# A change to a kernel

A Trainium2 kernel in raw Bass. Each change is traced through the code before it is run; then its result is given, and at the end why.

## The inputs

From the reference program:

~~~python
D_MODEL = 1024
BATCH = 1
SEQ = 512
DEPTH = 2
GRID_W = 64
D_GROUP = 256
N_GROUPS = 4
D_MIX = N_GROUPS * D_GROUP
HEAD_DIM = 64
CONV_A_WIDTH = 31
CONV_B_WIDTH = 3
SWA_Q_HEADS = D_GROUP // HEAD_DIM
SWA_KV_HEADS = 2
SWA_WINDOW = 128
SWA_BLOCK = 128
NA_HEADS = D_GROUP // HEAD_DIM
NA_KH_MAX = 8
NA_KW = 16
ROPE_THETA = 10000.0
EPS = 1e-6
NEG_INF = -1e30
SPLIT_SIZES = (
    D_GROUP, D_GROUP, D_GROUP,
    D_GROUP, D_GROUP, D_GROUP, D_GROUP,
    SWA_Q_HEADS * HEAD_DIM, SWA_KV_HEADS * HEAD_DIM,
    SWA_KV_HEADS * HEAD_DIM, D_GROUP,
    NA_HEADS * HEAD_DIM, NA_HEADS * HEAD_DIM,
    NA_HEADS * HEAD_DIM, D_GROUP,
)
D_IN = sum(SPLIT_SIZES)
POOL_GROUPS = 4
POOL_GROUP_DIM = D_MODEL // 16
POOL_WIDTH = POOL_GROUPS * POOL_GROUP_DIM
POOL_WINDOWS = (2, 4, 8, 16)
MLA_HEADS = 8
MLA_NOPE_DIM = D_MODEL // 16
MLA_ROPE_DIM = D_MODEL // 32
MLA_V_DIM = D_MODEL // 16
MLA_Q_RANK = 3 * D_MODEL // 8
MLA_KV_RANK = D_MODEL // 4
Q_BLOCK = 128
LRU_HEADS = 4
def setup_inputs(seed=0):
    out = dict(first_inputs(seed))
    for name, value in second_inputs(seed + 1).items():
        if name != "x":
            out[name + "_2"] = value
    return out
def setup_inputs(seed=0):
    import zlib
    import numpy as np
    out = dict(_drawn_inputs(seed))
    spreads = {}
    factors = {'conv_a_b': 4.096,
     'ln_a_g': 3.239,
     'ln_a_b': 8.0,
     'swa_sink': 8.0,
     'na_rpb': 8.0,
     'g_q_2': 8.0,
     'g_kv_2': 6.788,
     'b_lru_a_2': 48.336,
     'b_lru_x_2': 23.309,
     'b_gate_2': 8.0}
    for name, (base, spread) in spreads.items():
        noise = np.random.default_rng([zlib.crc32(name.encode()), seed]).standard_normal(out[name].shape)
        drawn = base * np.exp(spread * noise) if base else spread * noise
        out[name] = __import__('jax').numpy.asarray(drawn.astype(out[name].dtype))
    for name, factor in factors.items():
        out[name] = (out[name] * factor).astype(out[name].dtype)
    return out
~~~

## The kernel

This version passes the check below. Parts that the changes do not touch are left out, as marked.

~~~python
from contextlib import ExitStack
import numpy as np
import concourse.bass as bass
from concourse import mybir
F32 = mybir.dt.float32
F32R = mybir.dt.float32r
ALU = mybir.AluOpType
ACT = mybir.ActivationFunctionType
P = 128
S = 512
D = 1024
KT = D // P
DEPTH = 2
EPS = 1e-6
# ... lines 15 to 17 left out
CONV_A = 31
PAD_A = CONV_A // 2
POOLPAD = 16
# ... lines 21 to 25 left out
for _k, _w in (("conv_a_w", 2 * CONV_A), ("conv_a_b", 2), ("ln_g", 2), ("ln_b", 2),
# ... lines 27 to 39 left out
class Count:
    def __init__(self, sem, start, segments):
        self.sem, self.start, self.at_, off = sem, start, {}, 0
        for seg, reps, names in segments:
            for k, name in enumerate(names):
                assert (seg, name) not in self.at_, name
                self.at_[seg, name] = (off + k + 1, len(names))
            off += reps * len(names)
        self.total = off
        COUNTS.append(self)
    def at(self, l, name, seg="", i=0):
        k, step = self.at_[seg, name]
        return l * self.total + i * step + (self.start + k)
    def end(self):
        return self.start + DEPTH * self.total
class Own:
    def __init__(self, sem):
        self.sem, self.base, self.n, self.recent, self.outer = sem, 0, 0, [], []
    def step(self):
        self.n += 1
        self.recent.append((self.sem, self.base + self.n))
        return 1
    def reach(self, sem, value):
        self.recent.append((sem, value))
        return 1
    def event(self, count, l, name, seg="", i=0):
        return self.reach(count.sem, count.at(l, name, seg, i))
    def last(self, behind=0):
        return self.recent[max(0, len(self.recent) - 1 - behind)]
    def enter(self, i, per):
        self.outer.append((self.base, self.n, per))
        self.base, self.n = self.base + self.n + i * per, 0
        self.recent = 3 * [(self.sem, self.base)]
    def leave(self, times):
        base, n, per = self.outer.pop()
        assert self.n == per, f"the body counts {self.n}, not {per}"
        self.base, self.n = base, n + times * per
        self.recent = 3 * [(self.sem, self.base + self.n)]
B1_UNITS = ["a0", "a1", "dq", "dk", "dv", "dz", "bc", "bx", "bb", "cq", "ck", "cz", "bz", "az", "o0", "o1", "o2", "o3"]
B1_CHUNKS = [n for u in B1_UNITS for n in (("av" + u[1], "au" + u[1]) if u in ("a0", "a1") else (u + "0", u + "1"))]
# ... lines 80 to 86 stand in the diff
DVE_STEPS_H = 49
DVE_STEPS_M = 7
DVE_STEPS_F = 9
STEPS = 8
# ... lines 91 to 98 stand in the diff
        if i == STEPS:
            out += ["cq0", "cq1", "ck0", "ck1", "cv"]
        if i == 1:
            out.append("dv1")
        out += [f"pt{i}a"] if i < STEPS else [f"pt{i}a", f"pt{i}b"]
        fill = FILL.get(i, "")
        if i == LN_STEP + 4:
            out.append("y" + FILL[i - 1])
        if fill[:2] in ("bz", "az") and i != LN_STEP + 3:
            out.append("y" + fill)
        out.append(f"y{i}")
    return out
def filled(name):
    return [i for i, n in FILL.items() if n == name][0]
def head_names(jj):
    out = [f"k{jj}0", f"k{jj}1", f"q{jj}0", f"v{jj}"]
    for s in range(4):
        out += [f"pt{jj}{s}{b}" for b in ("ab" if s % 2 else "a")]
        if s == 0:
            out.append(f"q{jj}1")
        out.append(f"y{jj}{s}")
    return out
def build(nc, dram):
    COUNTS.clear()
    with ExitStack() as ctx:
        _build(nc, dram, ctx)
def _build(nc, dram, ctx):
    def sem(name):
        return ctx.enter_context(nc.semaphore(name))
    def sb(name, shape, dt=F32, where=ctx):
        return where.enter_context(nc.sbuf_tensor(name, shape, dt))
    def two(name, shape, where=ctx):
        return (sb(name + "_hi", shape, F32R, where), sb(name + "_lo", shape, F32R, where))
    X = sb("X", [P, KT, S])
# ... lines 133 to 135 left out
    W = two("W", [P, 2, 2048])
    PRE = sb("PRE", [P, 2, S])
    TMP = sb("TMP", [P, 2, S])
    ident = sb("ident", [P, P])
    ones = sb("ones", [P, P])
    PR = sb("PR", [P, 2, S])
    SM = sb("SM", [P, 16])
    NR = sb("NR", [P, 8])
    MEAN = sb("MEAN", [P, 8])
    EPA = sb("EPA", [P, 4])
    GX = sb("GX", [P, 2 * KT])
    SPARES = sb("SPARES", [P, 4])
    spare, spare_a, spare_v, EPSC = (SPARES[:, n:n + 1] for n in range(4))
    PARF = sb("PARF", [P, 6 * KT])
    banks = [ctx.enter_context(nc.psum_tensor(f"bank{i}", [P, S], F32)) for i in range(8)]
    G, SC, TB, OB, NB = banks[0:2], banks[2:4], banks[4:6], banks[6], banks[7]
    w_raw = [sem("w_raw0"), sem("w_raw1")]
    w_hi = sem("w_hi")
    w_lo = sem("w_lo")
    consts_in = sem("consts_in")
    gains_in = sem("gains_in")
    x_in = [sem(f"x_in{k}") for k in range(4)]
    start = sem("start")
    par_in = sem("par_in")
    bias_in = [sem("bias_in0"), sem("bias_in1")]
    rope_in = sem("rope_in")
    x_out = sem("x_out")
    ln_in, ln_out, ls_ready = sem("ln_in"), sem("ln_out"), sem("ls_ready")
    ls_abs, ls_exp = sem("ls_abs"), sem("ls_exp")
    act_step, dve_step, pool_step = sem("act_step"), sem("dve_step"), sem("pool_step")
    class Block:
        pass
    b1 = Block()
    b1.done = Count(sem("proj_done1"), 1, [("", 1, B1_CHUNKS)])
    split_names = b1_splits()
    b1.hi = Count(sem("split_hi1"), 0, [("", 1, split_names)])
    b1.lo = Count(sem("split_lo1"), 0, [("", 1, split_names)])
    b1.pre = Count(sem("pre1"), 0, [("", 1, [n for n in split_names if n[0] in "my"
                                              or n in ("cq0", "cq1", "ck0")])])
    freed = [c for c in B1_CHUNKS if c[:2] not in ("dq", "dk", "dv", "bc") and c != "ck1"]
    b1.free = Count(sem("proj_free1"), 1, [("", 1, freed)])
    b1.aux = Count(sem("act_aux1"), 0, [("", 1, ["av0", "av1", "dz0", "dz1", "bc0", "bc1", "cz0", "cz1", "ln0", "ln1",
                                                 "bz0", "bz1", "az0", "az1"])])
    steps = [str(i) for i in range(2 * STEPS)]
    b1.sc = Count(sem("scores1"), 0, [("", 1, steps)])
    b1.red = Count(sem("rowmax1"), 0, [("", 1, steps)])
    b1.ex = Count(sem("exp1"), 0, [("", 1, steps)])
    b1.pn = Count(sem("probs1"), 0, [("", 1, steps)])
    b1.tr = Count(sem("transposed1"), 0, [("", 1, steps)])
    b1.pv = Count(sem("attended1"), 1, [("", 1, steps)])
    norms1 = ["n", "mean", "var"]
    b1.acc = Count(sem("norm_acc1"), 0, [("", 1, norms1)])
    b1.ss = Count(sem("norm_sum1"), 0, [("", 1, norms1)])
    b1.ms = Count(sem("norm_mean1"), 0, [("", 1, ["n"])])
    b1.rt = Count(sem("norm_root1"), 0, [("", 1, ["n", "var"])])
    b1.dg = Count(sem("norm_diag1"), 0, [("", 1, ["n", "var"])])
    b1.bc = Count(sem("norm_spread1"), 0, [("", 1, ["n", "var"])])
    b1.vt = Count(sem("values_rows1"), 0, [("", 1, ["0", "1"])])
    b1.vd = Count(sem("values_done1"), 0, [("", 1, ["0", "1"])])
    b1.layer = Count(sem("layer1"), 1, [("", 1, ["end"])])
    b2 = Block()
    lats = ["kv0", "kv1", "q00", "q01", "q2", "kr"]
    pair_chunks = [f"{n}{jj}{s}" for jj in range(2) for n, s in
                   (("k", 0), ("q", 0), ("q", 1), ("v", 0), ("g", 0), ("g", 1), ("g", 2), ("g", 3))]
    gates = ["t0", "t1"]
    outs = [f"o{m}" for m in range(KT)]
    ups, downs = [f"u{m}" for m in range(KT)], [f"d{m}" for m in range(KT)]
    pools = ["lr0", "lr1", "pl0", "pl1"]
    b2.done = Count(sem("proj_done2"), 1, [("", 1, lats), ("h", 2, pair_chunks), ("mid", 1, pools + gates),
                                            ("m", 3, gates), ("out", 1, outs), ("f0", 1, ups),
                                            ("f", 3, downs + ups), ("f3", 1, downs)])
    mid = ["uc0", "uc1", "pm0", "pm1", "lh0", "lh1", "py0", "py1"]
    norm_tiles = [f"n{k}" for k in range(KT)]
    sp = [("", 1, norm_tiles + ["l0", "l3", "l4", "l1", "l2", "kr"]),
          ("h", 2, head_names(0) + head_names(1)), ("mid", 1, mid),
          ("m", 3, ["b0", "b1"]), ("m3", 1, ["b0", "b1"]),
          ("n2", 1, [f"e{k}" for k in range(KT)]), ("f0", 1, ups), ("f", 3, ups)]
    b2.hi = Count(sem("split_hi2"), 0, sp)
    b2.lo = Count(sem("split_lo2"), 0, sp)
    qnames = [f"q{jj}{a}" for jj in range(2) for a in range(2)]
    b2.pre = Count(sem("pre2"), 0, [("", 1, ["l3", "l4", "kr"]), ("h", 2, qnames), ("mid", 1, mid),
# ... lines 217 to 223 left out
    b2.aux = Count(sem("act_aux2"), 2, [("h", 2, [c for c in pair_chunks if c[0] == "g"]),
# ... lines 225 to 239 left out
    b2.acc = Count(sem("norm_acc2"), 0, [("", 1, norms2)])
# ... lines 241 to 251 left out
    with m1:
# ... lines 253 to 263 left out
        CA = t1("CA", [P, 2, S])
        CBX = t1("CBX", [P, 2 * S + P])
        CB = CBX[:, 0:2 * S].rearrange("p (a n) -> p a n", a=2)
        VT = CBX[:, :].rearrange("p (a n) -> p a n", a=2)
        CX = t1("CX", [P, 2, S + 2])
# ... lines 269 to 271 left out
    with m2:
# ... lines 273 to 292 left out
        with m2b:
            UP = t2("UP", [P, 2, S + POOLPAD], F32, m2b)
# ... lines 295 to 324 left out
    def _(pool):
# ... lines 326 to 335 left out
        with pool.Fori(0, UNITS // 2) as i:
            for s in range(2):
                pool.wait_ge(w_hi, 2 * i + s + 1)
                for kt in range(KT):
                    part = slice(256 * kt, 256 * kt + 256)
                    ins = nc.gpsimd.tensor_tensor(W[1][:, s, part], W_raw[:, s, part],
                                                  W[0][:, s, part].bitcast(F32), ALU.subtract)
                ins.then_inc(w_lo, 1)
# ... lines 344 to 352 left out
    def tiles(src):
        return lambda p, k: src[p][:, k, :]
    def chunk_pairs(s, c, src, kts=range(KT), at=0):
        return [([w_tile(p, s, at + k, c * P, P) for p in range(2)],
                 [src[p][:, kt, :] for p in range(2)]) for k, kt in enumerate(kts)]
    def token_major(pe, out, s, c, src, kts=range(KT), at=0):
        for t in range(4):
            mm = three(pe, out[:, t * P:(t + 1) * P],
                       [([src(p, kt)[:, t * P:(t + 1) * P] for p in range(2)],
# ... lines 362 to 364 left out
    def by_tiles(pe, slot, src, ready, between={}, out=G):
        last = [None, None]
        for kt in range(KT):
# ... lines 368 to 370 left out
            for c in range(2):
                for a, b in ((0, 0), (0, 1), (1, 0)):
                    last[c] = pe.matmul(out[c][:, :], w_tile(a, slot, kt, c * P, P), src[b][:, kt, :],
# ... lines 374 to 376 left out
    def pe_norm(pe, b, l, name, acc):
        pe_sums(pe, b, l, name, (acc,))
        pe_spread(pe, b, l, name)
    def pe_sums(pe, b, l, name, accs, ready=None):
        count, at = ready or (b.acc, l)
        pe.wait_ge(count.sem, count.at(at, name))
        for n, acc in enumerate(accs):
            for t in range(4):
                mm = pe.matmul(NB[:, 4 * n + t:4 * n + t + 1], acc[:, t * P:(t + 1) * P], ones[:, 0:1],
                               start=True, stop=True, skip_group_check=True)
        mm.then_inc(b.ss.sem, 1)
    def pe_spread(pe, b, l, name, diagonal=TMP[:, 0, :], bank=NB):
# ... lines 389 to 400 left out
    def pe_attend(pe, reach, values, probs):
# ... lines 402 to 404 left out
        for k, (n, qs) in enumerate(blocks):
            lo, hi = qs[0] * P, (qs[-1] + 1) * P
            for a, b in ((0, 0), (0, 1), (1, 0)):
                mm = pe.matmul(OB[:, lo:hi], values(a, n), probs[b][:, n, lo:hi], start=(k == 0 and a == 0 and b == 0),
                               stop=(k == len(blocks) - 1 and a == 1), skip_group_check=True)
        return mm
    def b1_bank(name):
        kind = TB if name in ("av1", "au1", "dv0", "dv1") else SC if name[:2] == "dq" else G
# ... lines 413 to 442 left out
    def _(pe):
# ... lines 444 to 447 left out
        for l in range(DEPTH):
            RAW, NORMED = operands(l)
            def free_bank(n):
                if n < 2:
                    pe.wait_ge(b1.free.sem, b1.free.at(l, "av0") - 1)
                    return
                name = {"dk0": "av0", "dk1": "au0", "dv0": "av1", "dv1": "au1", "dz0": "dk0",
                        "dz1": "dk1"}.get(B1_CHUNKS[n], B1_CHUNKS[n - 2])
                if B1_CHUNKS[n] in ("av1", "au1", "dq0", "dq1"):
# ... lines 457 to 459 left out
                else:
                    reader = b1.aux if ("", name) in b1.aux.at_ else b1.lo
                    pe.wait_ge(reader.sem, reader.at(l, "cv" if name == "ck1" else name))
            def chunk(name):
# ... lines 464 to 478 left out
                else:
                    mm = three(pe, out[:, :], chunk_pairs(k % 2, c, RAW if name in ("av1", "au1") else NORMED))
# ... lines 481 to 495 left out
            def values(c):
# ... lines 497 to 499 left out
                for t in range(4):
                    mm = pe.transpose(NB[:, t * P:(t + 1) * P], VT[:, c, HD + t * P:HD + (t + 1) * P], ident[:, :])
# ... lines 502 to 513 left out
            def attend(i):
# ... lines 515 to 521 left out
                if i < STEPS:
                    pair = i // 4
                    for k, (tile, r0, r1, slot, w) in enumerate(near_tiles(i)):
                        to = (slot - (1 if slot else 0)) // 2 * P if w == 1 else 0
                        for a, b in ((0, 0), (0, 1), (1, 0)):
                            mm = pe.matmul(OB[:, to:to + w * P], AV[a][r0:r1, tile, pair * P:(pair + 1) * P],
# ... lines 528 to 539 left out
            if l:
                chunk("av1")
# ... lines 542 to 558 left out
            for i in range(2 * STEPS):
                if i == 1:
                    values(1)
                if i == STEPS:
# ... lines 563 to 565 left out
                    chunk("cz0")
# ... lines 567 to 571 left out
                if i == LN_STEP + 3:
                    pe_spread(pe, b1, l, "var")
                if i == LN_STEP + 1:
                    pe.wait_ge(b1.acc.sem, b1.acc.at(l, "mean"))
                    for c in range(2):
                        mm = pe.matmul(NB[:, :], ones[:, :], CA[:, c, :], start=(c == 0), stop=(c == 1))
                    mm.then_inc(b1.ss.sem, 1)
                if i == LN_STEP + 2:
# ... lines 580 to 587 left out
        for l in range(DEPTH):
# ... lines 589 to 593 left out
            for mm in by_tiles(pe, 0, H, lambda kt: pe.wait_ge(b2.lo.sem, b2.lo.at(l, f"n{kt}")),
                               {2: lambda: pe_sums(pe, b2, l, "n", (ACC2,) if l else (ACC2, ACCG)),
                                6: lambda: pe_spread(pe, b2, l, "n", bank=OB)}):
# ... lines 597 to 613 left out
            for j in range(2):
                pe.wait_ge(b2.lo.sem, b2.lo.at(l, "l2"))
                for jj in range(2):
# ... lines 617 to 635 left out
                    token_major(pe, NB, slot, 1, lat, (3, 4), 3).then_inc(b2.done.sem, 1)
# ... lines 637 to 690 left out
            def small(name, src, operand, out):
                pe.wait_ge(b2.lo.sem, b2.lo.at(l, src, "mid"))
# ... lines 693 to 700 left out
            for c in range(2):
                small(f"a{c}", f"uc{c}", 6 + c, TB[c])
                small(f"x{c}", f"uc{c}", 6 + c, (OB, NB)[c])
# ... lines 704 to 710 left out
            def branches(seg, i):
                for c in range(2):
                    pe.wait_ge(b2.brf.sem, b2.brf.at(l, str(c), seg, i) - 2)
                    pe.wait_ge(b2.aux.sem, b2.aux.at(l, "rx1", "mid"))
                    pool_, mla, lru = ((SC[0], TB[0], SC[1]), (TB[1], OB, NB))[c]
# ... lines 716 to 728 left out
            pe.wait_ge(b2.lo.sem, b2.lo.at(l, "b1", "m", 2))
# ... lines 730 to 732 left out
            pe.wait_ge(b2.lo.sem, b2.lo.at(l, "b1", "m3"))
# ... lines 734 to 741 left out
            def up(first, seg, i, bank_read):
                for n in range(KT):
# ... lines 744 to 747 left out
                    else:
                        pe.wait_ge(b2.aux.sem, b2.aux.at(l, f"u{n - 2}", seg, i))
# ... lines 750 to 758 left out
            def down(first, seg, i, last_up):
                for n in range(KT):
                    if n % 2 == 0:
                        pe.wait_ge(w_lo, first + n // 2 + 3)
                    if n < 2:
                        pe.wait_ge(b2.aux.sem, last_up(b2.aux, 6 + n))
# ... lines 765 to 782 left out
        pe_sums(pe, bf, 0, "n", (ACC2,), (b2.acc, DEPTH))
        pe_spread(pe, bf, 0, "n", bank=OB)
    @block.scalar
    def _(act):
        own = Own(act_step)
        def load(dst, src, sem_):
            act.dma_start(dst, src).then_inc(sem_, 16)
# ... lines 790 to 792 left out
        for dst, src in ((ident[:, :], "ident"), (MS[:, :], "window"), (NM[:, :], "columns")):
            load(dst, dram[src], consts_in)
        def prep(b, l, k, after, step=0, back=0):
# ... lines 796 to 810 left out
        def root_of_sums(b, l, name, n):
# ... lines 812 to 815 left out
            nc.scalar.activation(NR[:, 0:4], NB[:, 0:4], ACT.Sqrt, bias=EPSC[:, :], scale=1.0 / n) \
                .then_inc(b.rt.sem, own.event(b.rt, l, name))
        def exps(b, l, name, reach, scale, sink=None, seg="", i=0):
            act.wait_ge(b.red.sem, b.red.at(l, name, seg, i))
            for q in range(2):
# ... lines 821 to 827 left out
                ins = nc.scalar.activation(part, part, ACT.Exp, bias=SM[:, 2 + q:3 + q], scale=scale, accum_out=SM[:, 4 + q:5 + q])
                if q:
                    ins.then_inc(b.ex.sem, own.event(b.ex, l, name, seg, i))
                else:
                    ins.then_inc(act_step, own.step())
# ... lines 833 to 855 left out
        for l in range(DEPTH):
            RAW, NORMED = operands(l)
            def begin(name):
# ... lines 859 to 862 left out
                if k == 1:
                    prep(1, l, 1, (b1.done, l, "av0"), back=1)
                else:
                    prep(1, l, k, (b1.done, l, B1_CHUNKS[2 * k - 3]))
            def chunk(name, begun=False):
# ... lines 868 to 886 left out
                elif kind in ("dz", "cz", "bz", "az"):
                    act.wait_ge(*own.last(1))
                    nc.scalar.activation(TH, bank_[:, :], ACT.Tanh, scale=0.5) \
                        .then_inc(b1.aux.sem, own.event(b1.aux, l, name))
                elif kind == "bc":
                    act.wait_ge(*own.last(1))
                    nc.scalar.activation(CB[:, c, :], bank_[:, :], ACT.Copy) \
                        .then_inc(b1.aux.sem, own.event(b1.aux, l, name))
# ... lines 895 to 909 left out
            begin("av0")
            root(b1, l, "n")
            begin("av1")
# ... lines 913 to 917 left out
            for c in range(2):
                act.wait_ge(b1.free.sem, b1.free.at(l, f"av{c}"))
                act.wait_ge(*own.last(1))
                nc.scalar.activation(CA[:, c, :], CA[:, c, :], ACT.Tanh, scale=0.5) \
                    .then_inc(b1.aux.sem, own.event(b1.aux, l, f"av{c}"))
# ... lines 923 to 934 left out
            def values(c):
                act.wait_ge(b1.vd.sem, b1.vd.at(l, str(c)))
                hi(b1, l, f"dv{c}", AV[0][:, :, c * P:(c + 1) * P], NB[:, :].rearrange("p (t n) -> p t n", t=4))
# ... lines 938 to 940 left out
            for i in range(2 * STEPS):
                if i == STEPS:
# ... lines 943 to 945 left out
                    chunk("cz0")
# ... lines 947 to 957 left out
                if i == LN_STEP + 3:
                    begin(FILL[i])
                if i == LN_STEP + 4:
                    chunk(FILL[i - 1], begun=True)
                if i in FILL and i != LN_STEP + 3:
                    chunk(FILL[i])
                if i == LN_STEP + 2:
# ... lines 965 to 973 left out
                if i == LN_STEP + 3:
                    for c in range(2):
                        act.wait_ge(ln_in, 2 * l + (c + 1))
                        act.wait_ge(*own.last(1))
                        nc.scalar.activation(TMP[:, c, :], CA[:, c, :], ACT.Tanh, scale=0.5) \
                            .then_inc(b1.aux.sem, own.event(b1.aux, l, f"ln{c}"))
# ... lines 980 to 999 left out
        for l in range(DEPTH):
# ... lines 1001 to 1025 left out
            for j in range(2):
                for jj in range(2):
# ... lines 1028 to 1042 left out
                    hi(b2, l, f"v{jj}", V2[0][:, :, :], NB[:, :].rearrange("p (t n) -> p t n", t=4), "h", j)
                    softmax(0)
                    for s in range(4):
# ... lines 1046 to 1063 left out
                        nc.scalar.activation(gate, gate, ACT.Tanh, bias=HB[:, bass.ds(4 * j + (4 + col), 1)],
                                             scale=0.5) \
                            .then_inc(b2.aux.sem, own.event(b2.aux, l, f"g{jj}{s}", "h", j))
# ... lines 1067 to 1069 left out
                        hi(b2, l, f"y{jj}{s}",
                           Y[0][r, bass.ds(2 * j + (2 + jj), 1), half * 256:(half + 1) * 256].rearrange(
                               "p a n -> p (a n)"), OB[r, 0:256], "h", j)
# ... lines 1073 to 1081 left out
            for c in range(2):
                act.wait_ge(b2.sm.sem, b2.sm.at(l, f"a{c}"))
                act.wait_ge(*own.last(1))
                nc.scalar.activation(L[:, c, 1, :], TB[c][:, :], ACT.Tanh, bias=HB[:, c:c + 1], scale=0.5) \
                    .then_inc(b2.aux.sem, own.event(b2.aux, l, f"ra{c}", "mid"))
                act.wait_ge(b2.sm.sem, b2.sm.at(l, f"x{c}"))
                act.wait_ge(*own.last(1))
                nc.scalar.activation(L[:, c, 2, :], (OB, NB)[c][:, :], ACT.Tanh, bias=HB[:, 2 + c:3 + c], scale=0.5) \
                    .then_inc(b2.aux.sem, own.event(b2.aux, l, f"rx{c}", "mid"))
# ... lines 1091 to 1093 left out
                nc.scalar.activation(L[:, c, 3, :], L[:, c, 1, :], ACT.Tanh, bias=LS[:, 12 + c:13 + c],
                                     scale=LS[:, 12 + c:13 + c]) \
                    .then_inc(b2.aux.sem, own.event(b2.aux, l, f"lt{c}", "mid"))
                act.wait_ge(*own.last(1))
                nc.scalar.activation(L[:, c, 4, :], L[:, c, 1, :], ACT.Exp, bias=LS[:, 14 + c:15 + c],
                                     scale=LS[:, 14 + c:15 + c]) \
                    .then_inc(b2.aux.sem, own.event(b2.aux, l, f"la{c}", "mid"))
                act.wait_ge(*own.last(0))
                nc.scalar.activation(L[:, c, 1, :], L[:, c, 4, :], ACT.Square) \
                    .then_inc(b2.aux.sem, own.event(b2.aux, l, f"sq{c}", "mid"))
# ... lines 1104 to 1106 left out
            for c in range(2):
                act.wait_ge(b2.lru.sem, b2.lru.at(l, f"c{c}"))
                act.wait_ge(*own.last(1))
                nc.scalar.activation(L[:, c, 1, :], L[:, c, 3, :], ACT.Sqrt) \
                    .then_inc(b2.aux.sem, own.event(b2.aux, l, f"rt{c}", "mid"))
            def gate_tanh(turn, seg, i, first, chunks=range(2)):
                for c in chunks:
                    act.wait_ge(b2.free.sem, b2.free.at(l, f"t{c}", seg, i))
                    act.wait_ge(*own.last(1))
                    nc.scalar.activation(PR[:, c, :], PR[:, c, :], ACT.Tanh, scale=0.5,
                                         bias=HB[:, bass.ds(turn + (first + c), 1)]) \
                        .then_inc(b2.aux.sem, own.event(b2.aux, l, f"t{c}", seg, i))
# ... lines 1119 to 1151 left out
            def up(k, step, seg, i, before):
                for n in range(KT):
# ... lines 1154 to 1159 left out
                    nc.scalar.activation(TMP[:, n % 2, :], G[n % 2][:, :], ACT.Relu) \
                        .then_inc(b2.aux.sem, own.event(b2.aux, l, f"u{n}", seg, i))
# ... lines 1162 to 1192 left out
    def _(dve):
        own = Own(dve_step)
        def lo(b, l, name, out, in_, hi_, seg="", i=0, half=False, behind=1):
            dve.wait_ge(b.hi.sem, b.hi.at(l, name, seg, i))
            dve.wait_ge(*own.last(behind))
            if half:
                ins = nc.vector.scalar_tensor_tensor(out, in_, 0.5, hi_.bitcast(F32), ALU.mult, ALU.subtract)
            else:
                ins = nc.vector.tensor_tensor(out, in_, hi_.bitcast(F32), ALU.subtract)
            ins.then_inc(b.lo.sem, own.event(b.lo, l, name, seg, i))
# ... lines 1203 to 1212 left out
        def diagonal(b, l, name, out, col):
            for t in range(4):
                dve.wait_ge(*own.last(1 if t else 0))
                ins = nc.vector.tensor_scalar(out[:, t * P:(t + 1) * P], ident[:, :], NR[:, col + t:col + t + 1],
                                              None, ALU.mult)
                if t == 3:
                    ins.then_inc(b.dg.sem, own.event(b.dg, l, name))
                else:
                    ins.then_inc(dve_step, own.step())
# ... lines 1222 to 1260 left out
        def mean(b, l, name, n=D, eps=None):
            dve.wait_ge(b.ss.sem, b.ss.at(l, name))
            dve.wait_ge(*own.last(1))
            if eps is None:
                ins = nc.vector.tensor_scalar(MEAN[:, 0:4], NB[:, 0:4], 1.0 / n, EPS, ALU.mult, ALU.add)
            else:
                ins = nc.vector.scalar_tensor_tensor(MEAN[:, 0:4], NB[:, 0:4], 1.0 / n, eps, ALU.mult, ALU.add)
            ins.then_inc(b.ms.sem, own.event(b.ms, l, name))
        def spread_scale(b, l, name):
            dve.wait_ge(b.ss.sem, b.ss.at(l, name))
            dve.wait_ge(*own.last(1))
            nc.vector.tensor_scalar(NR[:, 0:4], NB[:, 0:4], 1.0 / D, EPS, ALU.mult, ALU.add).then_inc(dve_step, own.step())
            dve.wait_ge(*own.last(0))
            nc.vector.reciprocal(NR[:, 0:4], NR[:, 0:4]).then_inc(dve_step, own.step())
            for t in range(4):
                dve.wait_ge(*own.last(1 if t else 0))
                ins = nc.vector.tensor_scalar(PR[:, 1, t * P:(t + 1) * P], ident[:, :], NR[:, t:t + 1], None, ALU.mult)
                if t == 3:
                    ins.then_inc(b.dg.sem, own.event(b.dg, l, name))
                else:
                    ins.then_inc(dve_step, own.step())
# ... lines 1282 to 1286 left out
        def squares(acc, src, first, ready=None):
            dve.wait_ge(*own.last(0))
            nc.vector.tensor_tensor(acc if first else PRE[:, 1, :], src, src, ALU.mult).then_inc(dve_step, own.step())
            if not first:
                dve.wait_ge(*own.last(0))
                ins = nc.vector.tensor_tensor(acc, acc, PRE[:, 1, :], ALU.add)
                if ready:
                    ins.then_inc(ready[0].sem, own.event(ready[0], ready[1], "n"))
                else:
                    ins.then_inc(dve_step, own.step())
# ... lines 1297 to 1312 left out
        def normalise(b, l, name, reach, sink, seg="", i=0):
# ... lines 1314 to 1318 left out
            nc.vector.reciprocal(SM[:, 6:8], SM[:, 4:6]).then_inc(dve_step, own.step())
            for q in range(2):
                dve.wait_ge(*own.last(q))
                part = PR[:, q, reach[q][0]:reach[q][1]]
                ins = nc.vector.tensor_scalar(part, part, SM[:, 6 + q:7 + q], None, ALU.mult)
                if q:
                    ins.then_inc(b.pn.sem, own.event(b.pn, l, name, seg, i))
                else:
                    ins.then_inc(dve_step, own.step())
        for tile in (HA, CX, PR):
            nc.vector.memset(tile[:, :, :], 0.0).then_inc(dve_step, own.step())
        dve.wait_ge(start, 1)
        dve.wait_ge(gains_in, 16)
        between, mix = (PARF[:, g:g + KT] for g in (GAINS["between"], GAINS["b2"][0]))
        dve.wait_ge(*own.last(1))
        nc.vector.tensor_tensor(GX[:, 0:KT], between, mix, ALU.mult).then_inc(dve_step, own.step())
        dve.wait_ge(*own.last(1))
        nc.vector.tensor_tensor(GX[:, KT:2 * KT], between, between, ALU.mult).then_inc(dve_step, own.step())
        for k in range(KT):
            if k % 2 == 0:
                dve.wait_ge(x_in[k // 2], 16)
            squares(ACC1[:, :], X[:, k, :], k == 0, (b1.acc, 0) if k == KT - 1 else None)
            norm_lo(b1, 0, k, PARF[:, k:k + 1])
        dve.wait_ge(consts_in, 16 * N_CONST)
        for l in range(DEPTH):
            dve.wait_ge(par_in, 16 * l + 16)
            dve.wait_ge(*own.last(1))
            nc.vector.tensor_scalar(PAR1[:, P1["conv_a_w"]:P1["conv_a_w"] + 2 * CONV_A], PAR1[:,
                                    P1["conv_a_w"]:P1["conv_a_w"] + 2 * CONV_A], 0.5, None, ALU.mult) \
                .then_inc(dve_step, own.step())
            RAW, NORMED = operands(l)
            mean(b1, l, "n")
            diagonals(b1, l, "n")
            dve.wait_ge(*own.last(1))
# ... lines 1353 to 1371 stand in the diff
                    if half == 0:
                        dve.wait_ge(bias_in[h % 2], 32 * l + 16 * (h // 2 + 1))
                        dve.wait_ge(*own.last(1))
                        nc.vector.scalar_tensor_tensor(BT[:, h % 2, :], BT[:, h % 2, :], 8.0, NM[:, :], ALU.mult,
                                                       ALU.add).then_inc(dve_step, own.step())
                    masks = [BT[:, h % 2, a:b] for a, b in (((0, 192), (192, 448)), ((192, 448), (448, 640)))[half]]
                    row_max(b1, l, str(i), b1_columns(i), masks, 0.125, 1.0)
                else:
                    masks = []
                    for q, (lo_, hi_) in enumerate(b1_reach(i)):
                        at = P * (b1_keys(i)[0] - 2 * (i % 2) - q + 2)
                        masks.append(MS[:, at + P * lo_:at + P * hi_])
                    row_max(b1, l, str(i), b1_columns(i), masks, 0.125, 1.0, sink=P1["sink"] + (i - STEPS) // 2)
            def softmax_rest(i):
                normalise(b1, l, str(i), b1_columns(i), True if i >= STEPS else None)
            def rope(name, c):
                bank_ = G[c]
                dve.wait_ge(*own.last(1))
                nc.vector.tensor_tensor(TMP[:, 0, :], bank_[:, :], COS1, ALU.mult).then_inc(dve_step, own.step())
                for q in range(2):
                    to, of = slice((q ^ 1) * HD, (q ^ 1) * HD + HD), slice(q * HD, q * HD + HD)
                    dve.wait_ge(*own.last(1))
                    ins = nc.vector.tensor_tensor(TMP[to, 1, :], bank_[of, :], SIN1[of, :], ALU.mult)
                    if q:
                        ins.then_inc(b1.free.sem, own.event(b1.free, l, name))
                    else:
                        ins.then_inc(dve_step, own.step())
                dve.wait_ge(*own.last(0))
                nc.vector.tensor_tensor(PRE[:, c, :], TMP[:, 0, :], TMP[:, 1, :], ALU.add) \
                    .then_inc(b1.pre.sem, own.event(b1.pre, l, name))
            def chunk(name):
                kind, c, bank_ = name[:2], B1_CHUNKS.index(name) % 2, b1_bank(name)
                if kind in ("bc", "o0"):
                    return
# ... lines 1406 to 1409 left out
                elif kind in ("dz", "cz"):
                    dve.wait_ge(b1.aux.sem, b1.aux.at(l, name))
# ... lines 1412 to 1416 left out
                elif kind == "bx":
                    dve.wait_ge(b1.aux.sem, b1.aux.at(l, f"bc{c}"))
# ... lines 1419 to 1421 left out
                    for j in range(3):
                        src, w = CX[:, c, j:j + S], par("conv_b_w", c * 3 + j)
                        if j == 0:
                            dve.wait_ge(*own.last(0))
                            nc.vector.tensor_scalar(CB[:, c, :], src, w, None, ALU.mult) \
                                .then_inc(dve_step, own.step())
                        else:
                            dve.wait_ge(*own.last(0))
                            nc.vector.scalar_tensor_tensor(CB[:, c, :], src, w, CB[:, c, :], ALU.mult, ALU.add) \
# ... lines 1431 to 1435 left out
                elif kind in ("bz", "az"):
                    i = [k for k, n in FILL.items() if n == name][0]
                    pre = PRE[:, (i + 1) % 2, :]
                    dve.wait_ge(b1.aux.sem, b1.aux.at(l, name))
# ... lines 1440 to 1442 left out
                    src, scale, tile = (CB, 0.5, 2 + c) if kind == "bz" else (CA, 0.25, c)
                    dve.wait_ge(*own.last(0))
                    nc.vector.scalar_tensor_tensor(pre, pre, scale, src[:, c, :], ALU.mult, ALU.mult) \
# ... lines 1446 to 1473 left out
            for k in range(KT + 1):
                if k < KT:
                    col = GAINS["b1"][l] + k
                    dve.wait_ge(*own.last(0))
                    nc.vector.scalar_tensor_tensor(PRE[:, k % 2, :], X[:, k, :], PARF[:, col:col + 1], NB[:, :],
                                                   ALU.mult, ALU.mult) \
                        .then_inc(b1.pre.sem, own.event(b1.pre, l, f"m{k}"))
                if k:
                    lo(b1, l, f"m{k - 1}", NORMED[1][:, k - 1, :], PRE[:, (k - 1) % 2, :], NORMED[0][:, k - 1, :])
                if k in (2, 6):
                    c = k // 4
                    for name, to in ((f"av{c}", CA[:, c, :]), (f"au{c}", HA[:, c, PAD_A:PAD_A + S])):
                        dve.wait_ge(b1.done.sem, b1.done.at(l, name))
                        dve.wait_ge(*own.last(1))
                        nc.vector.tensor_tensor(to, b1_bank(name)[:, :], RB1, ALU.mult) \
                            .then_inc(b1.free.sem, own.event(b1.free, l, name))
            for c in range(2):
                dve.wait_ge(b1.aux.sem, b1.aux.at(l, f"av{c}"))
                dve.wait_ge(*own.last(1))
                nc.vector.scalar_tensor_tensor(HA[:, c, PAD_A:PAD_A + S], CA[:, c, :], 1.0,
                                               HA[:, c, PAD_A:PAD_A + S], ALU.add, ALU.mult) \
                    .then_inc(dve_step, own.step())
            dve.wait_ge(*own.last(0))
            nc.vector.memset(spare_v[:, :], 0.0).then_inc(dve_step, own.step())
            conv_a(FIRST_TAPS[0])
            chunk("dq0")
            chunk("dq1")
            conv_a(FIRST_TAPS[1])
            chunk("dk0")
            conv_a(FIRST_TAPS[2])
            chunk("dk1")
            conv_a(FIRST_TAPS[3])
            softmax_max(0)
            conv_a(FIRST_TAPS[4])
            softmax_rest(0)
# ... lines 1509 to 1514 stand in the diff
                    lo_y(i - 1)
                if i == 1:
                    values(1)
                if i == STEPS:
                    for name in ("cq0", "cq1", "ck0", "ck1"):
                        chunk(name)
                    softmax_max(i)
                    softmax_rest(i)
                    chunk("cz0")
                if i < STEPS:
                    lo(b1, l, f"pt{i}a", near(PT1[1], i), TB[i % 2][:, :], near(PT1[0], i))
                else:
                    lo(b1, l, f"pt{i}a", PT1[1][:, 0:2, :], TB[0][:, :].rearrange("p (a n) -> p a n", a=2),
                       PT1[0][:, 0:2, :])
                    lo(b1, l, f"pt{i}b", PT1[1][:, 2, :], TB[1][:, 0:256], PT1[0][:, 2, :])
                n_taps = TAPS.get(i, 0)
                if i % STEPS < STEPS - 1:
                    softmax_max(i + 1)
                    conv_a(n_taps // 4)
                    n_taps -= n_taps // 4
                    softmax_rest(i + 1)
                conv_a(n_taps)
                if i == LN_STEP:
                    mark(b1.acc, l, "mean")
                if i == LN_STEP + 4:
                    chunk(FILL[i - 1])
                if i in FILL and i != LN_STEP + 3:
                    chunk(FILL[i])
                if i == LN_STEP + 1:
                    dve.wait_ge(b1.ss.sem, b1.ss.at(l, "mean"))
                    for c in range(2):
                        dve.wait_ge(*own.last(1))
                        nc.vector.scalar_tensor_tensor(CA[:, c, :], NB[:, :], -1.0 / (2 * P), CA[:, c, :],
                                                       ALU.mult, ALU.add) \
                            .then_inc(dve_step, own.step())
                    dve.wait_ge(*own.last(1))
                    nc.vector.tensor_tensor(ACC1[:, :], CA[:, 0, :], CA[:, 0, :], ALU.mult) \
                        .then_inc(dve_step, own.step())
                    dve.wait_ge(*own.last(1))
                    nc.vector.tensor_tensor(PRE[:, 0, :], CA[:, 1, :], CA[:, 1, :], ALU.mult) \
                        .then_inc(dve_step, own.step())
                    dve.wait_ge(*own.last(0))
                    nc.vector.tensor_tensor(ACC1[:, :], ACC1[:, :], PRE[:, 0, :], ALU.add) \
                        .then_inc(b1.acc.sem, own.event(b1.acc, l, "var"))
                if i == LN_STEP + 2:
# ... lines 1560 to 1565 left out
                nc.vector.scalar_tensor_tensor(PRE[r, i % 2, 0:256], OB[of:of + HD, 0:256], 0.5, ZB[r, h // 2,
                                               half * 256:(half + 1) * 256], ALU.mult, ALU.mult) \
                    .then_inc(b1.pre.sem, own.event(b1.pre, l, f"y{i}"))
                if i == LN_STEP + 3:
                    dve.wait_ge(b1.bc.sem, b1.bc.at(l, "var"))
                    for c in range(2):
                        dve.wait_ge(*own.last(1))
                        nc.vector.tensor_tensor(CA[:, c, :], CA[:, c, :], NB[:, :], ALU.mult) \
                            .then_inc(dve_step, own.step())
                        dve.wait_ge(*own.last(0))
                        nc.vector.tensor_scalar(CA[:, c, :], CA[:, c, :], par("ln_g", c), par("ln_b", c),
                                                ALU.mult, ALU.add).then_inc(ln_in, own.reach(ln_in, 2 * l + (c + 1)))
                    for c in range(2):
                        dve.wait_ge(b1.aux.sem, b1.aux.at(l, f"ln{c}"))
                        dve.wait_ge(*own.last(1))
                        ins = nc.vector.scalar_tensor_tensor(CA[:, c, :], TMP[:, c, :], 1.0, CA[:, c, :],
                                                            ALU.add, ALU.mult)
                        if c:
                            ins.then_inc(ln_out, own.reach(ln_out, l + 1))
                        else:
                            ins.then_inc(dve_step, own.step())
            lo_y(2 * STEPS - 1)
            assert next(taps, None) is None
            mark(b1.layer, l, "end")
            for k in range(KT):
# ... lines 1591 to 1595 left out
                if l + 1 < DEPTH:
                    squares(ACC1[:, :], X[:, k, :], k == 0, (b1.acc, l + 1) if k == KT - 1 else None)
                    col = GAINS["b1"][l + 1] + k
                    norm_lo(b1, l + 1, k, PARF[:, col:col + 1], NORMED)
                else:
# ... lines 1601 to 1608 left out
                    else:
                        nc.vector.scalar_tensor_tensor(ACCG, square, gain2, ACCG, ALU.mult, ALU.add) \
                            .then_inc(b2.acc.sem, own.event(b2.acc, 0, "n"))
# ... lines 1612 to 1614 left out
        def final_norm():
            for k in range(KT):
                col = GAINS["last"] + k
                dve.wait_ge(*own.last(1))
                nc.vector.scalar_tensor_tensor(X[:, k, :], X[:, k, :], PARF[:, col:col + 1], OB[:, :],
# ... lines 1620 to 1626 left out
        for l in range(DEPTH):
            if l:
                mean(b2, l, "n")
            else:
                dve.wait_ge(b2.ss.sem, b2.ss.at(l, "n"))
                dve.wait_ge(*own.last(1))
                nc.vector.tensor_scalar(MEAN[:, 4:8], NB[:, 0:4], 1.0 / D, EPS, ALU.mult, ALU.add) \
# ... lines 1634 to 1637 left out
                nc.vector.scalar_tensor_tensor(MEAN[:, 0:4], NB[:, 4:8], 1.0 / D, EPA[:, :], ALU.mult, ALU.add) \
# ... lines 1639 to 1647 left out
            def par(name, k=0):
                return PAR2[:, P2[name] + k:P2[name] + k + 1]
            dve.wait_ge(b2.bc.sem, b2.bc.at(l, "n"))
            dve.wait_ge(*own.last(1))
            nc.vector.tensor_copy(RB2[:, :], OB[:, :]).then_inc(dve_step, own.step())
# ... lines 1653 to 1658 left out
            mark(b2.acc, l, "kv")
            def q_latent(k):
# ... lines 1661 to 1664 left out
                nc.vector.scalar_tensor_tensor(lat(1, k), GT[:, 2 + k, :], par("g_lat", k), lat(0, k).bitcast(F32),
# ... lines 1666 to 1668 left out
                if k == 2:
                    mark(b2.acc, l, "q")
# ... lines 1671 to 1677 left out
            for k in (3, 4):
                dve.wait_ge(*own.last(1))
                nc.vector.scalar_tensor_tensor(PRE[:, k % 2, :], GT[:, k - 3, :], par("g_lat", k),
                                               NB[:, :], ALU.mult, ALU.mult) \
# ... lines 1682 to 1703 left out
            nc.vector.tensor_tensor(QS, CS2[:, :], NB[:, :], ALU.mult).then_inc(dve_step, own.step())
            dve.wait_ge(b2.hi.sem, b2.hi.at(l, "kr"))
            for a in range(2):
                dve.wait_ge(*own.last(1))
                ins = nc.vector.tensor_tensor(K2[1][64:96, a, :], PRE[64:96, 1, :], K2[0][64:96, a,
                                              :].bitcast(F32), ALU.subtract)
                if a:
                    ins.then_inc(b2.lo.sem, own.event(b2.lo, l, "kr"))
                else:
                    ins.then_inc(dve_step, own.step())
            dve.wait_ge(*own.last(1))
            nc.vector.memset(spare_v[:, :], 0.0).then_inc(dve_step, own.step())
            for j in range(2):
                for jj in range(2):
# ... lines 1718 to 1728 left out
                    def softmax(s):
                        masks = [MC[:, 384 - P * qb:512] for qb in (2 * (s % 2), 2 * (s % 2) + 1)]
                        row_max(b2, l, f"{jj}{s}", columns(b2_reach(s)), masks, 1.0, 96.0 ** -0.5, "h", j)
                        if s == 0:
                            lo(b2, l, f"v{jj}", V2[1][:, :, :], NB[:, :].rearrange("p (t n) -> p t n", t=4),
# ... lines 1734 to 1737 left out
                    def lo_y(s):
# ... lines 1739 to 1743 left out
                        lo(b2, l, f"y{jj}{s}", at(1), OB[r, 0:256], at(0), "h", j)
# ... lines 1745 to 1780 left out
            for c in range(2):
                receive(f"lr{c}", c)
                for t in range(4):
                    src, w = UP[:, c, POOLPAD - 3 + t:POOLPAD - 3 + t + S], par("conv_w", 4 * c + t)
                    dve.wait_ge(*own.last(0))
                    if t == 0:
                        nc.vector.tensor_scalar(L[:, c, 0, :], src, w, par("conv_b", c), ALU.mult, ALU.add) \
                            .then_inc(dve_step, own.step())
                    elif t < 3:
                        nc.vector.scalar_tensor_tensor(L[:, c, 0, :], src, w, L[:, c, 0, :], ALU.mult, ALU.add) \
                            .then_inc(dve_step, own.step())
                    else:
                        nc.vector.scalar_tensor_tensor(L[:, c, 0, :], src, w, L[:, c, 0, :], ALU.mult, ALU.add) \
# ... lines 1794 to 1797 left out
            for c in range(2):
# ... lines 1799 to 1812 left out
                for g, (sum_, w) in enumerate(sums):
# ... lines 1814 to 1823 left out
                    ins = nc.vector.tensor_tensor(PRE[r, c, 0:POOLPAD], PRE[r, c, 0:POOLPAD], u[r,
                                                  POOLPAD:2 * POOLPAD], ALU.subtract)
                    if g:
                        ins.then_inc(b2.pre.sem, own.event(b2.pre, l, f"pm{c}", "mid"))
                    else:
                        ins.then_inc(dve_step, own.step())
            for c in range(2):
                dve.wait_ge(b2.aux.sem, b2.aux.at(l, f"sq{c}", "mid"))
# ... lines 1832 to 1845 left out
            for c in range(2):
                dve.wait_ge(b2.aux.sem, b2.aux.at(l, f"rt{c}", "mid"))
# ... lines 1848 to 1855 left out
            for c in range(2):
                dve.wait_ge(b2.sm.sem, b2.sm.at(l, f"p{c}"))
                dve.wait_ge(*own.last(1))
                nc.vector.tensor_scalar(PRE[:, c, :], SC[c][:, :], par("scale", c), None, ALU.mult) \
# ... lines 1860 to 1865 left out
            def merged(seg, i, gates_at, tile):
                for c in range(2):
                    A_, B_, C_ = ((SC[0], TB[0], SC[1]), (TB[1], OB, NB))[c]
                    dve.wait_ge(b2.br.sem, b2.br.at(l, str(c), seg, i))
                    dve.wait_ge(b2.aux.sem, gates_at(c))
# ... lines 1871 to 1890 left out
            with dve.Fori(0, 3) as m:
                own.enter(m, DVE_STEPS_M)
                merged("m", m, lambda c: b2.aux.at(l, f"t{c}", "m", m) - 2, 2 * m)
# ... lines 1894 to 1898 left out
            merged("m3", 0, lambda c: b2.aux.at(l, f"t{c}", "m", 2), 6)
            for k in range(KT):
# ... lines 1901 to 1909 left out
                nc.vector.scalar_tensor_tensor(H[1][:, k, :], X[:, k, :], par("g_ffn", k), H[0][:, k, :].bitcast(F32),
# ... lines 1911 to 1915 left out
            mark(b2.acc, l, "e")
# ... lines 1917 to 1920 left out
            def up(seg, i):
                for n in range(KT):
                    dve.wait_ge(b2.aux.sem, b2.aux.at(l, f"u{n}", seg, i))
# ... lines 1924 to 1927 left out
            def down(seg, i, after=False):
                for n in range(KT):
# ... lines 1930 to 1935 left out
                    ins = nc.vector.tensor_tensor(X[:, n, :], X[:, n, :], scaled_, ALU.add)
                    if not after:
                        ins.then_inc(dve_step, own.step())
                        continue
                    ins.then_inc(b2.pre.sem, own.event(b2.pre, l, f"x{n}", seg))
                    squares(ACC2, X[:, n, :], n == 0, (b2.acc, l + 1) if n == KT - 1 else None)
# ... lines 1942 to 1947 left out
            nc.vector.tensor_copy(RB, NB[:, :]).then_inc(dve_step, own.step())
# ... lines 1949 to 2047 left out
def pack_params(a):
    par1, par2 = [], []
    for l in range(DEPTH):
        taps_a = a["conv_a_w"][l].reshape(CONV_A, 2, P).transpose(2, 1, 0).reshape(P, -1)
        taps_b = a["conv_b_w"][l].reshape(3, 2, P).transpose(2, 1, 0).reshape(P, -1)
        par1.append(np.concatenate([taps_a, columns_of(a["conv_a_b"][l]),
                                    columns_of(a["ln_a_g"][l]), columns_of(a["ln_a_b"][l]), taps_b,
                                    np.tile(a["swa_sink"][l][None, :], (P, 1))], 1))
        taps = a["conv_w_2"][l].reshape(4, 2, P).transpose(2, 1, 0).reshape(P, -1)
        par2.append(np.concatenate([columns_of(a["pool_scale_2"][l]),
                                    columns_of(a["g_q_2"][l]), columns_of(a["g_kv_2"][l]), taps,
# ... lines 2059 to 2093 left out
~~~

## The check

Each version is built for the chip and then run in the instruction-level simulator with its race detector on. The run must end, and the outputs must be finite and agree with the reference within bounds. A version can fail by a data race, a semaphore race, a deadlock, NaN or inf, wrong values, a read of memory that it has not written, or a refusal by the build. The simulator fills memory that was never written with NaN and refuses most reads of bytes that still belong to an earlier tile.

## Change 1, to the kernel above

~~~diff
--- before.py
+++ after.py
@@ -80,7 +80,7 @@
 B1_COLS = {"dq": 2560, "dk": 2816, "dv": 3072, "dz": 3328, "bc": 1024, "bx": 1280,
            "cq": 1792, "ck": 2048, "cz": 2304, "bb": 768, "bz": 1536, "az": 512}
 N_CONST = 3
-LN_STEP = 6
+LN_STEP = 7
 ACT_STEPS_H = 9
 ACT_STEPS_M = 1
 ACT_STEPS_F = 1
@@ -91,8 +91,8 @@
 FILL = {0: "dz0", 1: "dz1", 2: "bc0", 3: "bc1", 4: "bx0", 5: "bx1", 6: "bb0", 7: "bb1",
         8: "cz1", 9: "bz0", 10: "bz1", 11: "az0", 12: "az1", 14: "o00", 15: "o01"}
 LAST_Y = 5
-FIRST_TAPS = (15, 5, 6, 5, 2)
-TAPS = {0: 5, 1: 5, 2: 6, 3: 6, 4: 3, 5: 2, 6: 2}
+FIRST_TAPS = (6, 4, 7, 6, 2, 6)
+TAPS = {1: 6, 2: 6, 3: 6, 4: 3, 5: 3, 6: 4, 7: 3}
 def b1_splits():
     out = [f"n{k}" for k in range(KT)] + [f"m{k}" for k in range(KT)] + ["dq0", "dq1", "dk0", "dk1", "dv0"]
     for i in range(2 * STEPS):
@@ -1353,19 +1353,19 @@
             nc.vector.tensor_copy(RB1[:, :], NB[:, :]).then_inc(dve_step, own.step())
             def par(name, k=0):
                 return PAR1[:, P1[name] + k:P1[name] + k + 1]
-            taps = iter([(j, c) for j in range(CONV_A) for c in range(2)])
+            taps = iter([(j, c) for c in range(2) for j in range(CONV_A)])
             def conv_a(n):
                 for _ in range(n):
                     j, c = next(taps)
                     src, w = HA[:, c, j:j + S], par("conv_a_w", c * CONV_A + j)
+                    acc = (OB, NB)[c][:, :]
+                    dve.wait_ge(*own.last(0))
                     if j == 0:
-                        dve.wait_ge(*own.last(1))
-                        nc.vector.tensor_scalar(CA[:, c, :], src, w, par("conv_a_b", c), ALU.mult, ALU.add) \
-                            .then_inc(dve_step, own.step())
+                        ins = nc.vector.tensor_scalar(acc, src, w, par("conv_a_b", c), ALU.mult, ALU.add)
                     else:
-                        dve.wait_ge(*own.last(1))
-                        nc.vector.scalar_tensor_tensor(CA[:, c, :], src, w, CA[:, c, :], ALU.mult, ALU.add) \
-                            .then_inc(dve_step, own.step())
+                        ins = nc.vector.scalar_tensor_tensor(acc if j < CONV_A - 1 else CA[:, c, :], src, w, acc,
+                                                             ALU.mult, ALU.add)
+                    ins.then_inc(dve_step, own.step())
             def softmax_max(i):
                 if i < STEPS:
                     h, half = i // 2, i % 2
@@ -1509,6 +1509,7 @@
             def values(c):
                 lo(b1, l, f"dv{c}", AV[1][:, :, c * P:(c + 1) * P], NB[:, :].rearrange("p (t n) -> p t n", t=4),
                    AV[0][:, :, c * P:(c + 1) * P])
+            conv_a(FIRST_TAPS[5])
             values(0)
             for i in range(2 * STEPS):
                 if i:
~~~

### Trace

1. The diff, in order.
- `LN_STEP` goes from 6 to 7. It moves the layer-norm work, the deferral at `LN_STEP + 3` / `LN_STEP + 4`, and the order in `b1_splits`.
- `FIRST_TAPS` becomes (6,4,7,6,2,6) and `TAPS` becomes {1:6,2:6,3:6,4:3,5:3,6:4,7:3}.
- `taps` now iterates all 31 taps of c=0, then all of c=1.
- `conv_a` accumulates in OB (c=0) or NB (c=1). The last tap writes `CA[:, c, :]`, and every tap waits on `own.last(0)`.
- `conv_a(FIRST_TAPS[5])` is added before `values(0)`.

2. Tap counts. 6+4+7+6+2+6 = 31, so c=0 ends exactly before `values(0)`. 6+6+6+3+3+4+3 = 31, so c=1 runs at i=1..7. The total is 62 and `assert next(taps, None) is None` holds. In trip i=1, `conv_a(1)` comes first (6//4), then 5 more. In trip 7, `i % STEPS < STEPS - 1` is false, so `conv_a(3)` runs taps 28, 29, 30 and the last writes `CA[:, 1, :]`.

3. Operand legality. `scalar_tensor_tensor(acc, src, w, acc)` has one PSUM tensor input (acc), one SBUF input (HA) and an SBUF pointer scalar. The Trainium skill's PSUM page allows a Vector instruction one tensor input from PSUM and wants 4-byte writes there; both hold, since the banks are F32. One bank of 512 fp32 fits [P, S].

4. Does c=0 in OB meet another user? In the printed block-1 code OB is written by the attend step and read for `y{i}`. Attend for i=0 needs `PT1[1]`, which DVE writes by `lo(... f"pt{i}a" ...)` at i=0, after tap 30 of c=0. The waits inside attend (515 to 521) are left out, so that the hi-hi matmul also waits for it is not visible. In layer 1 the previous OB readers are DVE's own y steps. Nothing printed shows a conflict.

5. Does c=1 in NB meet the value transposes? PE's `values(1)` writes NB and ACT's `hi(... f"dv{c}" ... NB ...)` reads it. DVE's `values(1)` at i=1 passes `dve.wait_ge(b.hi.sem, ...)` for dv1 and reads NB itself. The first c=1 tap follows, with `dve.wait_ge(*own.last(0))`. `TAPS.get(0, 0)` is 0, so no tap touches NB between the two value transposes. The next NB writer is PE's mean matmul at i = LN_STEP+1 = 8, behind `pe.wait_ge(b1.acc.sem, b1.acc.at(l, "mean"))`, whose mark DVE issues at i=7 after the last tap. NB is held apart by those waits.

6. PRE halves after the shift. The deferred fill is now bz1 (key 10, `PRE[:, 1, :]`), run at i=11 before az0 (`PRE[:, 0, :]`) and y11 (half 1). Formerly it was bz0 in half 0, bz1 in half 1, y10 in half 0: the same pattern with parity swapped. `b1_splits` emits "ybz1", "yaz0", "y11" at i=11, which follows DVE's order. The split counts move with the constant because they are computed from `LN_STEP`.

7. Is every count computed from `LN_STEP`? `b1.aux` is a literal list: av0, av1, dz0, dz1, bc0, bc1, cz0, cz1, ln0, ln1, bz0, bz1, az0, az1. Start is 0 and total is 14. By `Count.at`, layer 0 values are cz1=8, ln0=9, ln1=10, bz0=11, bz1=12, az0=13, az1=14. The diff does not touch it.

8. ACT's real order of increments with `LN_STEP` = 6: cz1 at i=8; at i=9, which is LN_STEP+3, only `begin(FILL[i])`, then ln0 and ln1; at i=10 bz0, then bz1. That matches the list.

9. ACT's order with `LN_STEP` = 7. At i=8, `chunk(FILL[8])` gives cz1 and the semaphore stands at 8. At i=9, `if i in FILL and i != LN_STEP + 3` is true (9 != 10), so `chunk("bz0")` issues the Tanh with `.then_inc(b1.aux.sem, own.event(b1.aux, l, name))`. `own.event` calls `reach`, which returns 1, so the semaphore becomes 9. The names ln0 and ln1 are issued only at i=10. The list places both before bz0.

10. Who waits for bz0? DVE at i=9 also runs `chunk(FILL[i])` with FILL[9] = "bz0" and executes `dve.wait_ge(b1.aux.sem, b1.aux.at(l, name))`, a wait for 11. The semaphore is 9. It would need two more increments.

11. Can those come? The next ones in ACT program order are the ln0 and ln1 Tanh at i=10, each behind `act.wait_ge(ln_in, 2 * l + (c + 1))`. `ln_in` is raised only by DVE at `i == LN_STEP + 3`, which is i=10, after the i=9 wait in DVE's stream. DVE waits for ACT, and ACT's ln0 waits for DVE. The cycle closes on printed lines alone. ACT also recorded (b1.aux.sem, 11) in `own.recent`.

12. Could another engine raise `b1.aux`? Every printed increment is ACT's, and `own.event` on it appears only in the ACT block. The unseen ACT lines would have to issue extra increments absent from the list, which would break the passing kernel's counts.

13. Remaining places. `TMP[:, 0, :]` as var diagonal is built at i=9, after the bz0 fill, and the i=10 fill stays deferred, so that reuse keeps its spacing. The i=8 rope and layer-norm mean are sequential on DVE.

14. Weighing. The convolution move into PSUM appears ordered by the hi wait and the mean mark. The fixed `b1.aux` order is violated on every schedule in layer 0 at i=9: DVE wants 11, at most 9 is reachable. No earlier failure was found in steps 2 to 6. The run should stall there, with no output produced.

Verdict before the run: it deadlocks (chance of passing: 3 in 100).

### Result

The version deadlocked.

~~~text
DeadlockException: Deadlock detected!
simulate(): machine quiescent with 29 timeline(s) still parked — deadlock:
  core 0 I-11964: parked on SemWait { wait: SyncWait { sync_type: semaphore, id: 129, ant_name: Some("act_aux1"), wait_mode: sem_ge_imm, wait_value: Some(11), wait_reg: None }, receive_overhead_ns: 11 }
  core 0 I-1237: parked on SemWait { wait: SyncWait { sync_type: semaphore, id: 140, ant_name: Some("norm_diag1"), wait_mode: sem_ge_imm, wait_value: Some(2), wait_reg: None }, receive_overhead_ns: 29 }
  core 0 I-15985: parked on SemWait { wait: SyncWait { sync_type: semaphore, id: 103, ant_name: Some("w_lo"), wait_mode: sem_ge_reg, wait_value: None, wait_reg: Some("SP_tmp_59") }, receive_overhead_ns: 0 }
  core 0 I-172: parked on SemWait { wait: SyncWait { sync_type: semaphore, id: 102, ant_name: Some("w_hi"), wait_mode: sem_ge_reg, wait_value: None, wait_reg: Some("Pool_tmp_169") }, receive_overhead_ns: 35 }
[cut]
~~~

## Trying a fix

Steps 7 to 11 found it: I-11964 is parked on `act_aux1` for 11, the layer 0 count of bz0. I-1237's `norm_diag1` 2 is the later "var" wait; the rest is cut. The `b1.aux` list must place bz0 before ln0, ln1, and bz1 after them.

~~~diff
--- before.py
+++ after.py
@@ -175,6 +175,6 @@
     freed = [c for c in B1_CHUNKS if c[:2] not in ("dq", "dk", "dv", "bc") and c != "ck1"]
     b1.free = Count(sem("proj_free1"), 1, [("", 1, freed)])
-    b1.aux = Count(sem("act_aux1"), 0, [("", 1, ["av0", "av1", "dz0", "dz1", "bc0", "bc1", "cz0", "cz1", "ln0", "ln1",
-                                                 "bz0", "bz1", "az0", "az1"])])
+    b1.aux = Count(sem("act_aux1"), 0, [("", 1, ["av0", "av1", "dz0", "dz1", "bc0", "bc1", "cz0", "cz1", "bz0", "ln0",
+                                                 "ln1", "bz1", "az0", "az1"])])
     steps = [str(i) for i in range(2 * STEPS)]
     b1.sc = Count(sem("scores1"), 0, [("", 1, steps)])
~~~

With the new order bz0 is 9, ln0 and ln1 are 10 and 11, bz1 is 12, which is ACT's order at i=8 to 11. The total stays 14, so layer 1 keeps its offset. The remaining risk is a fault the stall hid: a bank or scratch reuse in a left-out line, such as the attend waits on OB, or `PRE[:, 0, :]` shared by the squares and y8. The printed waits speak against it. Chance of passing: 80 in 100.

The patched version passed the check.

The patched version passed, which confirms that the order of the `b1.aux` names was the fault and that no fault hid behind it in the simulator; it was not run on a chip. The patch cures the fault: it reorders names and adds no instruction or wait. It gives up no overlap and no part of the change. The try's "the rest is cut" is not exact: the message also prints two waits, on `w_lo` and `w_hi`, with their counts in registers, and only what follows those is cut. The list remains a literal that fits `LN_STEP = 7`; no other printed place needs mending.

## Why change 1 failed

The rule comes from the code: `own.event` raises a semaphore by one whatever the name, while `Count.at` takes the value to wait for from the name's place in the list, so a counted name must stand where its increment is issued. With `LN_STEP = 6` the deferral at trip 9 put bz0 after the layer-norm Tanh instructions, as the literal list has it. A chip would hang as well (not run), since the wait cannot be met; the Trainium skill's hang page lists unsatisfiable semaphore waits as a usual cause.

The trace in hindsight. The trace's forecast of a deadlock was right. Steps 7 to 11 decided it, and they hold. The patched version keeps the PSUM convolution, so its run settles for the simulator the open point of step 4 about OB and bears out step 5 about NB; nothing about the chip follows from that. Step 4 rested on the left-out waits of attend and said so. Step 12 partly rested on unseen ACT lines; the patched version's pass agrees with its reading that they add no increments absent from the list.

To carry over. When a constant that schedules work inside a loop is moved, compare each hand-written list of semaphore names with the new issue order on the engine that increments; lists computed from the constant follow it, literal ones do not.
